# A change to a kernel

A Trainium2 kernel in raw Bass. Each change is traced through the code before it is run; then its result is given, and at the end why.

## The inputs

From the reference program:

~~~python
D_MODEL = 1024
BATCH = 1
SEQ = 512
DEPTH = 2
HEAD_DIM = 64
N_HEADS = D_MODEL // HEAD_DIM
ATTN_DIM = N_HEADS * HEAD_DIM
D_FF = 256 * ((8 * D_MODEL // 3 + 255) // 256)
ROPE_THETA = 10000.0
RMS_EPS = 1e-6
N_A_LAYERS = DEPTH // 2
N_B_LAYERS = DEPTH - N_A_LAYERS
MOBA_BLOCK = 256
MOBA_TOPK = 3
MOBA_Q_CHUNK = 16
DILATED_BRANCHES = ((128, 1), (512, 4), (2048, 16))
N_BRANCHES = len(DILATED_BRANCHES)
N_SUBLAYERS = 3
kernel_name = "yoco_moba_longnet_macaron_adaln"
_drawn_inputs = setup_inputs
def setup_inputs(seed: int = 0) -> dict:
    key = jax.random.key(seed)
    ks = jax.random.split(key, 17)
    D, F = D_MODEL, D_FF
    def w(k, shape, fan_in, gain=1.0):
        return jax.random.normal(k, shape, jnp.float32) * (gain * fan_in ** -0.5)
    def norm_gain(k, shape):
        return 1.0 + 0.05 * jax.random.normal(k, shape, jnp.float32)
    return {
        "x": jax.random.normal(ks[0], (BATCH, SEQ, D), jnp.float32),
        "c": jax.random.normal(ks[1], (BATCH, D), jnp.float32),
        "ada_w": w(ks[2], (DEPTH, D, N_SUBLAYERS * 3 * D), D, 0.5),
        "ada_b": 0.02 * jax.random.normal(ks[3], (DEPTH, N_SUBLAYERS * 3 * D), jnp.float32),
        "norm_g": norm_gain(ks[4], (DEPTH, N_SUBLAYERS, D)),
        "ffn_w_gate": w(ks[5], (DEPTH, 2, D, F), D),
        "ffn_w_up": w(ks[6], (DEPTH, 2, D, F), D),
        "ffn_w_down": w(ks[7], (DEPTH, 2, F, D), F),
        "moba_w_qkv": w(ks[8], (N_A_LAYERS, D, 3 * ATTN_DIM), D),
        "moba_w_o": w(ks[9], (N_A_LAYERS, ATTN_DIM, D), ATTN_DIM),
        "kv_ada_w": w(ks[10], (D, 2 * D), D, 0.5),
        "kv_ada_b": 0.02 * jax.random.normal(ks[11], (2 * D,), jnp.float32),
        "kv_norm_g": norm_gain(ks[12], (D,)),
        "kv_w": w(ks[13], (D, N_BRANCHES * 2 * ATTN_DIM), D),
        "dil_w_q": w(ks[14], (N_B_LAYERS, D, N_BRANCHES * ATTN_DIM), D),
        "dil_w_o": w(ks[15], (N_B_LAYERS, ATTN_DIM, D), ATTN_DIM),
        "final_g": norm_gain(ks[16], (D,)),
    }
def setup_inputs(seed=0):
    import zlib
    import numpy as np
    out = dict(_drawn_inputs(seed))
    spreads = {}
    factors = {'ada_b': 2.789, 'norm_g': 3.48, 'kv_ada_b': 8.0, 'kv_norm_g': 8.0}
    for name, (base, spread) in spreads.items():
        noise = np.random.default_rng([zlib.crc32(name.encode()), seed]).standard_normal(out[name].shape)
        drawn = base * np.exp(spread * noise) if base else spread * noise
        out[name] = __import__('jax').numpy.asarray(drawn.astype(out[name].dtype))
    for name, factor in factors.items():
        out[name] = (out[name] * factor).astype(out[name].dtype)
    return out
~~~

## The kernel

This version passes the check below. Parts that the changes do not touch are left out, as marked.

~~~python
from contextlib import ExitStack
import numpy as np
import concourse.bass as bass
from concourse import mybir
F32 = mybir.dt.float32
F32R = mybir.dt.float32r
BF16 = mybir.dt.bfloat16
ALU = mybir.AluOpType
ACT = mybir.ActivationFunctionType
P = 128
D = 1024
S = 512
F = 2816
HEADS = 16
# ... lines 15 to 19 left out
G = HEADS // 4
HALF = HD // 2
NB = 3
# ... lines 23 to 32 left out
UNIT0, PAIR0 = {}, {}
# ... lines 34 to 45 left out
FIRST_COLS = 2 * P
FIRST_ROWS = 4
# ... lines 48 to 53 left out
X_PARTS = 4
# ... lines 55 to 60 left out
STEPS, EARLY = 16, 4
# ... lines 62 to 65 left out
FIRST_SUBSTEPS = {"A": {0: (8,), 1: (9,)} | {step: SUBSTEPS["A"][step] for step in range(2, 14)},
                  "B": {step: (step + 10,) for step in range(14)}}
# ... lines 68 to 76 stand in the diff
OUT_FIRST = 4
OUT_AHEAD = ((0, (0, 1)), (0, (2, 3)), (1, (0, 1)), (1, (2, 3)))
LAG = {"A": 2, "B": 6}
SLOTS = {"A": 4, "B": 8}
ROWS = STEPS * G
# ... lines 82 to 88 left out
OUT_SUBSTEPS = {
# ... lines 90 to 95 left out
OUT_LOW = {layer: {step: n for step, n in high.items() if n < 9} for layer, high in OUT_HIGH.items()}
OUT_ADD = {"A": {0: 0, 1: 1, 6: 2, 7: 3, 10: 4, 13: 5, 17: 6, 19: 7}, "B": {1: 0, 2: 1, 11: 2, 12: 3, 15: 4, 17: 5, 21: 6, 23: 7}}
# ... lines 98 to 106 stand in the diff
NEXT_ROWS = ((0, 1), (2, 3), (4, 5), (6, 7))
LATE = ("mixA", "kv", "mixB")
LATE_SPLIT = {"mixA": {1: 2, 5: 3}, "kv": {1: 2, 5: 3}, "mixB": {1: 2, 4: 3}}
# ... lines 110 to 112 left out
def build(nc, x_t, c_col, ada_first, ada, ada_bias, gains, gate_up, down, mixa_w, kv_w, mixb_w, cos_t, sin_t,
          mask_a, mask_b, lanes_in, ident_in, out):
    with ExitStack() as ctx:
        def sem(name):
            return ctx.enter_context(nc.semaphore(name))
        def sb(stack, name, shape, dt=F32):
# ... lines 119 to 125 left out
        tmp = sb(ctx, "tmp", [P, 5, S])
# ... lines 127 to 158 left out
        with ExitStack() as mixer_space:
            cos = sb(mixer_space, "cos", [P, S])
            sin = sb(mixer_space, "sin", [P, S])
            rotated = sb(mixer_space, "rotated", [P, 2, S])
            rot_st = sb(mixer_space, "rot_st", [P, 2, 2, S], F32R)
            v_out = sb(mixer_space, "v_out", [P, 4, TT, 2, HD], F32R)
            q_st = sb(mixer_space, "q_st", [P, 2, NB, S], F32R)
            k_hi = sb(mixer_space, "k_hi", [P, 2, NB, S], F32R)
            k_lo = sb(mixer_space, "k_lo", [P, 2, NB, S], F32R)
# ... lines 168 to 205 left out
        pt_a = ((pt_hi[:], pt_lo[:]), (second_pt(q_st), second_pt(k_hi)))
        spare_slots = v_out[:].rearrange("p j t a d -> p (j t a d)")[:, 0:2 * S].rearrange("p (n s) -> p n s", n=2)
        def p_slot(layer, st):
            n = st % SLOTS[layer]
            return probs[:, n, :] if n < 6 else spare_slots[:, n - 6, :].bitcast(F32)
# ... lines 211 to 217 stand in the diff
        w_lo_done = [sem("w_lo_done0"), sem("w_lo_done1")]
        unit_used = sem("unit_used")
        pair_free = sem("pair_free")
# ... lines 221 to 240 left out
        xar_done, h_hi_done, h_lo_done = sem("xar_done"), sem("h_hi_done"), sem("h_lo_done")
        rope_done = sem("rope_done")
        q_stored, k_stored, v_stored = sem("q_stored"), sem("k_stored"), sem("v_stored")
        q_direct = sem("q_direct")
        q_landed, k_landed = sem("q_landed"), sem("k_landed")
        v_landed = [sem("v_landed0"), sem("v_landed1")]
        rot_hi_done, rot_lo_done = sem("rot_hi_done"), sem("rot_lo_done")
        v_hi_done = sem("v_hi_done")
        rb_kept_done = sem("rb_kept_done")
        def per_mixer(name):
            return {"A": sem(name + "_a"), "B": sem(name + "_b")}
        s_done, negmax_done, exp_done = per_mixer("s_done"), per_mixer("negmax_done"), per_mixer("exp_done")
# ... lines 253 to 265 left out
        carrier = sem("carrier")
# ... lines 267 to 278 left out
        def rope_before(name):
            return {"mixA": 0, "kv": 16, "mixB": 40}[name]
        def w_dma(sp, u, slot, src, first=False):
# ... lines 282 to 408 left out
            def spread():
                pe.wait_ge(diag_done, r + 1)
                nc.tensor.matmul(rb, ones[:], diag[:].rearrange("p t n -> p (t n)"),
                                 start=True, stop=True).then_inc(rb_done, 1)
# ... lines 413 to 443 left out
        def pe_pair(pe, u0, pair, bank, ks, in_hi, in_lo, k_ready=None, between=None):
# ... lines 445 to 536 left out
                elif TAIL_BANK[tile] == 4 or TAIL_BANK[tile] == 3 and layer == "B":
# ... lines 538 to 575 left out
        def pe_mixer(pe, name):
# ... lines 577 to 579 left out
            hd0, lag = 0 if is_a else HEADS, LAG[layer]
            def substep(g, n):
                pair, k = n // KT, n % KT
                unit = n // 4
# ... lines 584 to 586 left out
                if n % 4 == 0:
                    pe.wait_ge(w_lo_done[unit % 2], g * 6 + u0 + unit - unit % 2 + 2)
                if is_a:
                    bank = mixa_bank(g, pair)
                    if k == 0:
                        pe.wait_ge(pair_free, g * 3 + p0 + pair + 1)
# ... lines 593 to 598 left out
                else:
                    if n % 4 == 0:
                        pe.wait_ge(pair_free, g * 3 + p0 + pair + (1 if unit in (0, 2, 4) or first or second else 2))
                        if first and unit == 4:
                            pe.wait_ge(rb_kept_done, LATE.index("mixB") + 1)
# ... lines 604 to 615 left out
                elif n > 20 - 1 and not is_a and isinstance(g, int) and g == G - 1:
                    mm.then_inc(h_read, 1)
# ... lines 618 to 627 stand in the diff
                        pe.wait_ge(negmax_done["A"], st)
                    past = slice(0, (i + 1) * P)
                    nc.tensor.matmul(s_ps[:, past], q_st[:, 0, sl, tile], k_hi[:, 0, sl, past], start=True, stop=False)
                    nc.tensor.matmul(s_ps[:, past], q_st[:, 0, sl, tile], k_lo[:, 0, sl, past],
                                     start=False, stop=True).then_inc(s_done["A"], 1)
# ... lines 633 to 644 left out
                mm.then_inc(s_done["B"], 1)
# ... lines 646 to 716 left out
            def group(g, a, following):
# ... lines 718 to 726 left out
                wo = "wo" + layer
                def early(n):
                    if following is not None:
                        substep(following, n)
                    else:
                        pe_out_part(pe, wo, OUT_AHEAD[n])
                gemm = g is not None
                pre = FIRST_PRE[layer] if g == 1 else PRE[layer]
                steps = FIRST_SUBSTEPS[layer] if g == 1 else SUBSTEPS[layer]
                for n in range(EARLY, pre):
                    if gemm:
# ... lines 738 to 747 stand in the diff
            group(G - 1, G - 2, None)
            wo, a = "wo" + layer, G - 1
            for s in range(STEPS + lag + 2):
                subs = [lambda part=part: pe_out_part(pe, wo, part) for part in OUT_SUBSTEPS[layer].get(s, ())]
                begin(a * STEPS + s, subs[:1], subs[1:])
# ... lines 753 to 759 left out
        def ada_dma(sp, block, k, first=False):
# ... lines 761 to 764 left out
        def ada_add(dve, block, k):
# ... lines 766 to 773 left out
            else:
                dve.wait_ge(ada_added, adds_before(block) + k)
                nc.vector.scalar_tensor_tensor(out=ada_acc[:], in0=ada_raw[:, slot, :],
                                               scalar=c_act[:, k:k + 1], in1=ada_acc[:],
                                               op0=ALU.mult, op1=ALU.add).then_inc(ada_added, 1)
# ... lines 779 to 786 left out
        def first_add(dve, chunk, rows):
# ... lines 788 to 791 left out
            for r in rows:
                for v in FIRST_CHUNKS[chunk]:
                    acc, row = ada0[:, v, 0:FIRST_COLS], v % 2 * FIRST_ROWS + r
# ... lines 795 to 1041 left out
        def act_residual(act, name, u0, p0, ks, r, res, late=None):
# ... lines 1043 to 1072 left out
        def dve_residual(dve, name, u0, p0, ks, r, res, block, factor, col_n, ada_block=None, late=None):
# ... lines 1074 to 1080 left out
            def body(i, last):
                for b in range(2):
# ... lines 1083 to 1096 left out
                    for j in range(2):
# ... lines 1098 to 1100 left out
                        nc.vector.tensor_tensor(tmp[:, 2, :], tmp[:, 2, :], tmp[:, j, :],
                                                ALU.add).then_inc(sum_done, 1)
# ... lines 1103 to 1109 left out
        def act_ffn(act, f, r_next, late=None):
            name = f"ffn{f}"
            u0, p0 = UNIT0[name], PAIR0[name]
            def body(i, last=False):
                for b in range(2):
                    u, p = i * 4 + u0 + 2 * b, i * 2 + p0 + b
                    act.wait_ge(unit_used, u + 2)
                    act.wait_ge(pair_free, p + 1)
                    nc.scalar.activation(silu_g[:, b, :], ps[:, 2 * b, :], ACT.Silu).then_inc(silu_done, 1)
                    w_split_hi(act, u + 3, 1)
                    act.wait_ge(pair_free, p + 3)
                    t = i * 2 + b
                    t = slice(t, t + 1) if isinstance(t, int) else bass.ds(t, 1)
                    nc.scalar.copy(act_hi[:, t, :], prod[:, b:b + 1, :]).then_inc(act_hi_done, 1)
# ... lines 1124 to 1130 left out
            act_residual(act, name, u0 + 2 * FT, p0 + FT, DOWN_KS, r_next, (0, 2, 3, 5)[f], late)
        def dve_ffn(dve, f, r_next, block, col_n, late=None):
            name = f"ffn{f}"
# ... lines 1134 to 1140 stand in the diff
                space_free()
            def body(i, q0=None, block=None, summed=None):
                for b in range(2):
# ... lines 1144 to 1153 left out
                    nc.vector.tensor_tensor(prod[:, b, :], ps[:, 2 * b + 1, :], silu_g[:, b, :],
                                            ALU.mult).then_inc(pair_free, 1)
# ... lines 1156 to 1183 left out
        def sp_ffn(sp, f):
            u0 = UNIT0[f"ffn{f}"]
            block0 = ADA_IN_FFN.get(f)
            def body(i, q0=None, block=None, last=False):
                for b in range(2):
                    for kh in range(2):
                        src = down[f, 0] if last and b == 1 else gate_up[f, i * 2 + b + 1]
# ... lines 1191 to 1237 left out
        def rot_buffer(late):
            if late is None:
                return rot_st[:]
            return att[:, 4 - 4 * late:8 - 4 * late, :].bitcast(F32R).rearrange("p (a h) t -> p a h t", a=2)
        def rope_multiply(dve, x1, x2, rope_n, halves=(0, 1), early=False):
            if 0 in halves:
                dve.wait_ge(rope_done, rope_n)
            factors = ((x1, cos), (x2, sin), (x2, cos), (x1, sin))
            for half in halves:
                for n in (2 * half, 2 * half + 1):
                    src, table = factors[n]
                    op = nc.vector.tensor_tensor(tmp[:, n, :], ps[:, src, :], table[:], ALU.mult)
                if half == 0 and early:
# ... lines 1251 to 1257 stand in the diff
                    return views
                to, *of = views
                return (to.rearrange("p (t c l) -> p c t l", t=4, c=4),
                        *(v.rearrange("p (c t l) -> p c t l", t=4, c=4) for v in of))
            if late is not None:
                pool.wait_ge(late_rope, 2 * LATE.index(late) + 1)
            elif half_n is not None:
                pool.wait_ge(first_half, half_n)
            else:
# ... lines 1267 to 1272 stand in the diff
                pool.wait_ge(pair_free, pair + 3)
            nc.gpsimd.tensor_tensor(*operands(1), ALU.add).then_inc(rope_done, 1)
        def rot_high(act, n, busy, busy_n, late=None):
            if busy is None:
                for half in range(2):
                    act.wait_ge(rope_done, n * 2 + half + 1)
                    op = nc.scalar.copy(rot_buffer(late)[:, 0, half, :], rotated[:, half, :])
                op.then_inc(rot_hi_done, 1)
                return
            act.wait_ge(rope_done, n * 2 + 2)
            act.wait_ge(busy, busy_n)
            nc.scalar.copy(rot_buffer(late)[:, 0], rotated[:]).then_inc(rot_hi_done, 1)
        def rot_low(dve, n, late=None):
            st = rot_buffer(late)
            dve.wait_ge(rot_hi_done, n + 1)
            nc.vector.tensor_tensor(st[:, 1], rotated[:], st[:, 0].bitcast(F32),
                                    ALU.subtract).then_inc(rot_lo_done, 1)
        def rot_store(pool, n, dst, dst_sem, late=None):
            st = rot_buffer(late)
# ... lines 1292 to 1297 stand in the diff
            return ps[:, bank + half, :].rearrange("p (t j d) -> p t j d", t=2, j=4)
        def v_high(act, bank, n, used):
            act.wait_ge(unit_used, used)
            act.wait_ge(v_stored, n * 16)
            for half in range(2):
                nc.scalar.copy(v_part(half, 0), v_ps(bank, half)).then_inc(v_hi_done, 1)
        def v_low(dve, bank, n, halves=(0, 1)):
# ... lines 1305 to 1308 left out
            if 1 in halves:
                op.then_inc(pair_free, 1)
        def v_store(pool, pair, dst):
            pool.wait_ge(pair_free, pair + 3)
            pool.sem_inc(carrier, 1)
# ... lines 1314 to 1322 left out
        def act_kv(act, block):
            u0, n0 = UNIT0["kv"], rope_before("kv") // 2
# ... lines 1325 to 1336 stand in the diff
                    for q in range(2):
                        nc.scalar.copy(v_both_part(q, half, 0), v_both_ps(q, half)).then_inc(v_hi_done, 1)
            for i, rows in enumerate(NEXT_ROWS):
# ... lines 1340 to 1345 left out
        def dve_kv(dve, block, gain_row, col_n):
            u0, p0 = UNIT0["kv"], PAIR0["kv"]
            dve.wait_ge(tables_in, 16 * 3 + 32)
            n0 = rope_before("kv") // 2
            def body(i, first=False):
# ... lines 1351 to 1367 left out
                for half in range(2):
                    dve.wait_ge(v_hi_done, i * 4 + 8 + 2 * half + 2)
                    for q in range(2):
                        op = nc.vector.tensor_tensor(v_both_part(q, half, 1), v_both_ps(q, half),
                                                     v_both_part(q, half, 0).bitcast(F32), ALU.subtract)
                        if half == 1:
                            op.then_inc(pair_free, 1)
# ... lines 1375 to 1381 left out
        def pool_kv(pool):
            p0 = PAIR0["kv"]
            def body(i, first=False):
                for q in range(2):
# ... lines 1386 to 1392 stand in the diff
                    g, b = divmod(2 * i + q, NB)
# ... lines 1394 to 1409 left out
        def load_tables(sp, name):
            sp.wait_ge(unit_used, UNIT0[name])
            sp.wait_ge(sq_done, 8 * (ROUND[name] + 1))
            sp.wait_ge(ada_summed, {"mixA": 8, "kv": 14, "mixB": 20}[name])
# ... lines 1414 to 1416 left out
            if name == "mixA":
                sp.dma_start(m_a[:], mask_a).then_inc(tables_in, 16)
            if name == "mixB":
# ... lines 1420 to 1436 stand in the diff
        def head_weighed(sp, layer, a, j):
# ... lines 1438 to 1440 left out
            elif layer == "B":
# ... lines 1442 to 1453 stand in the diff
            head_weighed(sp, layer, a, j)
            if layer == "A":
                sp.dma_start(v_st[:, j % 2, 0].rearrange("p t a d -> p (t a d)").bitcast(F32),
                             dram_v["A"][a, j, :, 0, :]).then_inc(v_landed[j % 2], 16)
                return
            for c in range(4):
                sp.dma_start(v_st[32 * c:32 * c + 32, j % 2, 0].rearrange("p t a d -> p t (a d)").bitcast(F32),
                             dram_v["B"][a, j, :, 0, :].rearrange("(u l) (t n) -> l u t n", l=32, t=4)[:, :, c, :]
                             ).then_inc(v_landed[j % 2], 16)
            sp.dma_start(v_st[:, j % 2, 1:NB].rearrange("p b t a d -> p (b t a d)").bitcast(F32),
# ... lines 1464 to 1474 stand in the diff
                q_rows(sp, rot_st, rope_before("mixA") // 2 + 1, 0, q_landed)
                return
            if layer == "B" and j == 0:
# ... lines 1478 to 1486 stand in the diff
                return
            if j == 0:
                sp.wait_ge(q_stored, (a + 1) * 16)
            elif j == 1 and layer == "B":
                sp.wait_ge(q_stored, a * 48 + 64 + 48)
# ... lines 1492 to 1500 stand in the diff
                w_dma(sp, u0 + j, j % 2, weights[j])
            load_tables(sp, name)
            w_dma(sp, u0 + 3, 1, weights[3])
            def unit(g, j):
                w_dma(sp, g * 6 + u0 + j, j % 2, weights[g * 6 + j])
# ... lines 1506 to 1520 left out
            def group_b(g, a):
                if a is None:
# ... lines 1523 to 1526 left out
                    load_k(sp, "B", g, 1)
                    load_v(sp, "B", g, 1)
                    for j in range(6, 10):
                        unit(g, j)
# ... lines 1531 to 1547 stand in the diff
            group(0, None)
            for g in range(1, G):
                group(g, g - 1)
            a = G - 1
            def out_unit(n):
                w_dma(sp, u0 + n, n % 2, weights[n])
            def loads(j):
                load_k(sp, layer, a, j)
                load_q(sp, layer, a, j)
            if layer == "A":
# ... lines 1558 to 1563 left out
                out_unit(30)
                out_unit(31)
                loads(3)
                out_unit(32)
# ... lines 1568 to 1585 stand in the diff
            is_a, lag = layer == "A", LAG[layer]
            u0 = UNIT0[name]
            rope0 = rope_before(name) // 2
            def rot(g, pair):
                first = isinstance(g, int) and g == 0
                if first and pair < 2 or first and not is_a:
# ... lines 1592 to 1606 stand in the diff
                if is_a:
# ... lines 1608 to 1619 left out
            def round_pt(st):
                i = st % 4
                act.wait_ge(t_done[layer], st + 1)
                if is_a:
# ... lines 1624 to 1626 left out
                    src, dst = turned(st)[:, 0:i + 1, :], pt_a[h % 2][0][:, 0:i + 1, i, :]
                else:
                    first = 1 if i == 0 else 0
                    src, dst = turned(st)[:, first:4, :], pt_hi[:, i, first:4, :]
                nc.scalar.copy(dst, src).then_inc(pt_hi_done[layer], 1)
            def fold_copy(h):
                to, of = (slice(0, 64), slice(64, 128)) if h % 2 == 0 else (slice(64, 128), slice(0, 64))
# ... lines 1634 to 1636 left out
                nc.scalar.copy(folded[to, :], o_ps[of, :]).then_inc(fold_copied[layer], 1)
# ... lines 1638 to 1642 left out
            def collect(st):
                if (st - lag) % 4 == 1 and st - lag >= 5:
                    fold_copy((st - lag) // 4 - 1)
                if 0 <= st - lag < ROWS:
                    round_pt(st - lag)
# ... lines 1648 to 1716 left out
        def pool_out_in(pool, name, k):
            pool.wait_ge(h_hi_done, h_count(name) + k + 1)
            nc.gpsimd.tensor_tensor(classes(h_lo[:, k, :]), out_view(name)(att[:, k, :]),
                                    classes(h_hi[:, k, :].bitcast(F32)),
                                    ALU.subtract).then_inc(out_in_low, 1)
# ... lines 1722 to 1755 left out
        def dve_mixer(dve, name, g_block, col_n, stored):
# ... lines 1757 to 1782 left out
            def spread(h):
                dve.wait_ge(exp_done["B"], 8 * h + 8)
                for e in range(2):
                    nc.vector.tensor_tensor(spread_in[:, :, e], stats[:, h % 2, :, 1 - e, :].unsqueeze(3).to_broadcast([P, 2, 4, 4]),
                                            quadrant.unsqueeze(1).unsqueeze(1).to_broadcast([P, 2, 4, 4]),
                                            ALU.mult).then_inc(spread_ready, 1)
            def find_gap(h):
# ... lines 1790 to 1794 left out
                nc.vector.tensor_reduce(partner[:].rearrange("p s e y -> p (s e y)"),
                                        picked[:].rearrange("p k y x -> p (k y) x"),
                                        mybir.AxisListType.X, ALU.add).then_inc(exchanged, 1)
# ... lines 1798 to 1801 left out
            def joint_factor(h):
# ... lines 1803 to 1805 left out
                nc.vector.tensor_tensor(weight[:], weight[:], stats[:, h % 2, 1], ALU.add).then_inc(weight_done, 1)
                dve.wait_ge(weight_done, 2 * h + 2)
                nc.vector.reciprocal(factor_b[:, h % 2], weight[:]).then_inc(factor_done["B"], 1)
            def split_pt(st):
# ... lines 1810 to 1812 left out
                src = turned(st)[:, 0:i + 1, :] if is_a else turned(st)[:, first:4, :]
                hi, lo = (pt[:, 0:i + 1, i, :] if is_a else pt[:, i, first:4, :]
                          for pt in (pt_a[st // 4 % 2] if is_a else (pt_hi, pt_lo)))
                nc.vector.tensor_tensor(lo, src, hi.bitcast(F32), ALU.subtract).then_inc(pt_lo_done[layer], 1)
            def fold_add(h):
                rows = slice(0, 64) if h % 2 == 0 else slice(64, 128)
                dve.wait_ge(fold_copied[layer], h + 1)
                view = "p (t c l) -> p t c l"
                if is_a:
                    to, of = att[rows, h // 2, :], (o_ps[rows, :], folded[rows, :])
                else:
                    to = att[rows, h // 2, :].rearrange("p (c t l) -> p t c l", c=4, t=4)
                    of = (o_ps[rows, :].rearrange(view, t=4, c=4), folded[rows, :].rearrange(view, t=4, c=4))
# ... lines 1826 to 1831 stand in the diff
                    negated_max(st)
                if joins:
# ... lines 1834 to 1841 stand in the diff
                if 0 <= st - lag < ROWS:
                    split_pt(st - lag)
            def read_out(g, pair, half):
                dve.wait_ge(unit_used, g * 6 + u0 + 2 * pair + 2)
                if is_a and pair == 2:
                    v_low(dve, mixa_bank(g, pair), g, (half,))
                elif is_a:
                    bank = mixa_bank(g, pair)
                    rope_multiply(dve, bank, bank + 1, g * 4 + rope0 + 2 * pair, (half,),
                                  isinstance(g, int) and g == 0)
                else:
                    banks = 2 * pair % 3, (2 * pair + 1) % 3
                    if isinstance(g, int) and g == 0:
                        banks = FIRST_BANKS[2 * pair:2 * pair + 2]
# ... lines 1856 to 1861 stand in the diff
                        out = isinstance(g, int) and g * 6 + j >= 6 * G
                        w_split_lo(dve, g * 6 + u0 + j, j % 2, out_width(g * 6 + j - 6 * G) if out else UNIT)
# ... lines 1864 to 1890 left out
                if first:
                    read_out(g, 0, 0)
# ... lines 1893 to 1907 stand in the diff
            group(0, None, True, False, True)
            groups(dve, is_a, lambda g: group(g, g - 1, True, True, True))
            group(G - 1, G - 2, True, True, False)
            wo, a = "wo" + name[-1], G - 1
# ... lines 1912 to 1914 left out
            for s in range(STEPS + lag + 2):
                begin(a * STEPS + s)
                if s in OUT_IN[layer] and OUT_IN[layer][s] == OUT_BY_POOL:
# ... lines 1918 to 1926 stand in the diff
            p0, rope0, wo = PAIR0[name], rope_before(name), "wo" + layer
# ... lines 1928 to 1939 left out
            def begin(st):
                if is_a and 1 <= st <= ROWS:
                    scale(st - 1)
                if not is_a and 5 <= st < ROWS + 5:
                    scale(st - 5)
            def add(g, pair):
# ... lines 1946 to 1952 stand in the diff
                    return
                n = g * (2 if is_a else 3) + rope0 // 2 + pair
# ... lines 1955 to 1988 stand in the diff
                if s in POOL_IN[layer]:
                    pool_out_in(pool, wo, POOL_IN[layer][s])
                begin((G - 1) * STEPS + s)
            w_split_lo(pool, UNIT0[wo] + 9, 1)
        block = ctx.enter_context(nc.Block())
        @block.sync
        def _(sp):
            sp.dma_start(c_in[:], c_col).then_inc(c_landed, 16)
            for n in range(X_PARTS):
                part = slice(n * KT // X_PARTS, (n + 1) * KT // X_PARTS)
                sp.dma_start(x[:, part, :], x_t[:, part, :]).then_inc(x_in[n], 16)
# ... lines 2000 to 2133 left out
    row = np.arange(P)
# ... lines 2135 to 2143 left out
    row = np.arange(P)
# ... lines 2145 to 2201 left out
    first = ada[:, :2 * D].reshape(2, FIRST_ROWS, P, 2, KT, P).transpose(4, 0, 2, 1, 3, 5)
# ... lines 2203 to 2231 left out
~~~

## The check

Each version is built for the chip and then run in the instruction-level simulator with its race detector on. The run must end, and the outputs must be finite and agree with the reference within bounds. A version can fail by a data race, a semaphore race, a deadlock, NaN or inf, wrong values, a read of memory that it has not written, or a refusal by the build. The simulator fills memory that was never written with NaN and refuses most reads of bytes that still belong to an earlier tile. The race detector takes semaphore waits and drains, with what follows from them, as order. Queue order serves between TensorE's matmuls and transposes, except in the row-tile case below; on another engine it does not order a compute instruction's write after an earlier compute instruction's read, whatever the distance. It also counts as data races, when nothing orders them, two engines on one PSUM bank and 32-partition quadrant, reads included; two matmuls from different row tiles of one tiling mode into one bank and quadrant; and two Pool instructions in which different Q7 cores both read or both write the same 16 partitions, the cores being counted from each operand's start partition. A wait on an engine's compute instruction covers its earlier compute instructions. Most reads of SBUF or PSUM bytes last written under another tensor's name are refused, padding included.

## Change 1, to the kernel above

~~~diff
--- before.py
+++ after.py
@@ -68,9 +68,9 @@
 SPLIT_HI = {0: 3, 2: 4, 5: 5, 9: 6, 13: 7}
 SPLIT_LO = {1: 3, 3: 4, 6: 5, 10: 6, 15: 7}
 READ_OUT = {"mixA": {1: ((0, 0),), 2: ((0, 1),), 7: ((1, 0),), 8: ((1, 1),), 15: ((2, 0), (2, 1))},
-            "mixB": {1: ((0, 0),), 2: ((0, 1),), 7: ((1, 0),), 8: ((1, 1),), 14: ((2, 0), (2, 1))}}
-ROT_HI = {"mixA": {4: 0, 10: 1}, "mixB": {4: 0, 10: 1, 15: 2}}
-ROT_LO = {"mixA": {5: 0, 11: 1}, "mixB": {5: 0, 11: 1, 15: 2}}
+            "mixB": {0: ((0, 0),), 1: ((0, 1),), 6: ((1, 0),), 7: ((1, 1),), 14: ((2, 0), (2, 1))}}
+ROT_HI = {"mixA": {4: 0, 10: 1}, "mixB": {3: 0, 9: 1, 15: 2}}
+ROT_LO = {"mixA": {5: 0, 11: 1}, "mixB": {4: 0, 10: 1, 15: 2}}
 X_FIRST = {"ffn0": 0, "woA": 4, "ffn1": 12, "ffn2": 16, "woB": 20, "ffn3": 28}
 OUT_K = 6
 OUT_N = OUT_K * P
@@ -98,9 +98,9 @@
 OUT_IN = {"A": {4: 5, 12: 6}, "B": {0: 4, 8: 5, 16: 6}}
 POOL_ROWS = (0, 1, 2, 3, 4, 6)
 POOL_IN = {"A": {13: 6}, "B": {0: 4, 17: 6}}
-POOL_IN_AHEAD = {"mixA": {11: (0,), 12: (1,), 13: (2,), 14: (3,), 15: (4,)}, "mixB": {12: (0, 1), 13: (2,), 14: (3,)}}
+POOL_IN_AHEAD = {"mixA": {11: (0,), 12: (1,), 13: (2,), 14: (3,), 15: (4,)}, "mixB": {11: (0,), 12: (1,), 13: (2,), 15: (3,)}}
 OUT_BY_POOL = 5
-OUT_IN_AHEAD = {"mixA": {10: (0,), 11: (1,), 12: (2,), 13: (3,), 14: (4,)}, "mixB": {11: (0, 1), 12: (2,), 13: (3,)}}
+OUT_IN_AHEAD = {"mixA": {10: (0,), 11: (1,), 12: (2,), 13: (3,), 14: (4,)}, "mixB": {10: (0,), 11: (1,), 12: (2,), 13: (3,)}}
 TAIL_BANK = (2, 0, 1, 3, 4, 6, 5, 2)
 WARM_SUM = {"mixA": 10, "ffn1": 17, "kv": 10, "mixB": 10, "ffn3": 17, "final": 13}
 WARM_ROOT, WARM_NORM = 6, 12
@@ -211,7 +211,7 @@
         def scratch(name, shape):
             return nc.dram_tensor(name, shape, F32, kind="Internal").ap()
         dram_q = {"A": scratch("qa", (G, P, 4, 1, S)), "B": scratch("qb", (G, P, 4, NB, S))}
-        dram_k = {"A": scratch("ka", (G, P, 4, 1, S)), "B": scratch("kb", (G, P, 4, NB, S))}
+        dram_k = {"A": scratch("ka", (G, 2, P, 2, 2, 1, S)), "B": scratch("kb", (G, 2, P, 2, 2, NB, S))}
         dram_v = {"A": scratch("va", (G, 4, P, 1, TT * 2 * HD)), "B": scratch("vb", (G, 4, P, NB, TT * 2 * HD))}
         w_landed = [sem("w_landed0"), sem("w_landed1")]
         w_hi_done = sem("w_hi_done")
@@ -618,10 +618,10 @@
             def score(st):
                 h, i, sl = st // 4, st % 4, st // 4 % 2
                 if i == 0:
-                    pe.wait_ge(k_landed, 128 * (hd0 + h) + 128)
-                    pe.wait_ge(q_landed, 64 * (hd0 + h) + 64)
+                    pe.wait_ge(k_landed, 32 * (hd0 + h) + 32)
+                    pe.wait_ge(q_landed, 16 * (hd0 + h) + 16)
                     if h % 4 == 0 and not is_a:
-                        pe.wait_ge(q_direct, h // 4 * 64 + 128)
+                        pe.wait_ge(q_direct, h // 4 * 16 + 32)
                 tile, s_ps = slice(i * P, (i + 1) * P), scores(layer, st)
                 if is_a:
                     if st >= 1:
@@ -738,10 +738,11 @@
                         substep(g, n)
                 for s in range(STEPS):
                     subs = [lambda n=n: substep(g, n) for n in steps.get(s, ())] if gemm else []
-                    if s == 15:
-                        subs.insert(0, lambda: early(0))
+                    ahead = s - (15 if is_a or following is None else 14)
+                    if ahead >= 0:
+                        subs.insert(0, lambda: early(ahead))
                     begin(a * STEPS + s, subs[:1], subs[1:])
-                for n in range(1, EARLY):
+                for n in range(ahead + 1, EARLY):
                     early(n)
             group(0, None, 1)
             groups(pe, is_a, lambda g: group(g, g - 1, g + 1))
@@ -1134,7 +1135,7 @@
             u0, p0 = UNIT0[name], PAIR0[name]
             block0 = ADA_IN_FFN.get(f)
             def space_free():
-                dve.wait_ge(k_stored, 16 * (4 if f == 1 else 16))
+                dve.wait_ge(k_stored, 64 * (4 if f == 1 else 16))
                 dve.wait_ge(v_stored, 16 * (4 if f == 1 else 16))
                 dve.wait_ge(q_stored, 16 * (16 if f == 3 else 4))
             if f == 3:
@@ -1251,7 +1252,7 @@
                     op.then_inc(first_half, 1)
             if 1 in halves:
                 op.then_inc(pair_free, 1)
-        def rope_add(pool, pair, n, late=None, half_n=None, chunks=False):
+        def rope_add(pool, pair, n, late=None, half_n=None, chunks=False, halves=2):
             def operands(half):
                 views = rotated[:, half, :], tmp[:, 2 * half, :], tmp[:, 2 * half + 1, :]
                 if not chunks:
@@ -1267,6 +1268,8 @@
                 pool.wait_ge(pair_free, pair + 3)
             pool.wait_ge(rot_lo_done, n)
             nc.gpsimd.tensor_tensor(*operands(0), ALU.subtract).then_inc(rope_done, 1)
+            if halves == 1:
+                return
             if late is not None:
                 pool.wait_ge(late_rope, 2 * LATE.index(late) + 2)
             elif half_n is not None:
@@ -1292,6 +1295,13 @@
             pool.wait_ge(rot_lo_done, n + 1)
             pool.sem_inc(carrier, 1)
             pool.dma_start(dst, st.rearrange("p a h t -> p (a h) t").bitcast(F32)).then_inc(dst_sem, 16)
+        def k_store(pool, n, dst, late=None):
+            st = rot_buffer(late)
+            pool.wait_ge(rot_lo_done, n + 1)
+            for copy in range(2):
+                for part in range(2):
+                    pool.sem_inc(carrier, 1)
+                    pool.dma_start(dst[part, :, copy], st[:, part].bitcast(F32)).then_inc(k_stored, 16)
         def v_part(half, part):
             return v_out[:, :, 2 * half:2 * half + 2, part, :].rearrange("p j t d -> p t j d")
         def v_ps(bank, half):
@@ -1325,12 +1335,12 @@
             def body(i, first=False):
                 if first:
                     w_split_hi(act, i * 8 + u0 + 5, 1)
-                    rot_high(act, n0, k_stored, 64)
+                    rot_high(act, n0, k_stored, 256)
                 for j in range(6 if first else 2, 10):
                     w_split_hi(act, i * 8 + u0 + j, j % 2)
                     if j in (4, 6):
                         n = j // 2 - 2
-                        rot_high(act, i * 2 + n + n0, k_stored, i * 32 + 16 * n + 64)
+                        rot_high(act, i * 2 + n + n0, k_stored, i * 128 + 64 * n + 256)
                 act.wait_ge(unit_used, i * 8 + u0 + 8)
                 act.wait_ge(v_stored, i * 32 + 64)
                 for half in range(2):
@@ -1386,7 +1396,7 @@
                     n = i * 2 + q + rope_before("kv") // 2
                     rope_add(pool, i * 4 + p0 + q, n, "kv" if first and q == 0 else None, chunks=(2 * i + q) % NB == 0)
                     g, b = divmod(2 * i + q, NB)
-                    rot_store(pool, n, dram_k["B"][g, :, :, b, :], k_stored)
+                    k_store(pool, n, dram_k["B"][g, :, :, :, :, b, :])
                 for q in range(2):
                     pool.wait_ge(pair_free, i * 4 + p0 + 2 + q + 3)
                     pool.sem_inc(carrier, 1)
@@ -1420,17 +1430,20 @@
                 sp.dma_start(m_b[:], mask_b).then_inc(tables_in, 16)
                 sp.dma_start(lanes[:], lanes_in).then_inc(tables_in, 16)
         TABLES = {"mixA": 48, "kv": 80, "mixB": 144}
-        def load_rows(sp, tile, dram, a, j, copy, part, half, landed, n_b=None):
-            n_b = dram.shape[3] if n_b is None else n_b
-            row = 64 * copy + 32 * half
-            to = tile[row:row + 32, 0, j % 2:j % 2 + 1, :] if dram.shape[3] == 1 else tile[row:row + 32, j % 2, 0:n_b, :]
-            sp.dma_start(to.rearrange("p b t -> p (b t)").bitcast(F32),
-                         dram[a, 32 * j:32 * j + 32, 2 * part + half, 0:n_b, :]
-                         .rearrange("p b t -> p (b t)")).then_inc(landed, 16)
+        def load_head(sp, tile, src, j, landed):
+            to = tile[:, 0, j % 2:j % 2 + 1, :] if src.shape[1] == 1 else tile[:, j % 2]
+            sp.dma_start(to.bitcast(F32), src).then_inc(landed, 16)
+        def load_q_head(sp, layer, a, j, n_b=None):
+            rows = dram_q[layer][a, 32 * j:32 * j + 32].rearrange("p f b t -> (p f) b t")
+            if layer == "A":
+                sp.dma_start(q_st[:, 0, j % 2, :].bitcast(F32), rows[:, 0, :]).then_inc(q_landed, 16)
+                return
+            n_b = NB if n_b is None else n_b
+            sp.dma_start(q_st[:, j % 2, 0:n_b, :].bitcast(F32), rows[:, 0:n_b, :]).then_inc(q_landed, 16)
         def head_scored(sp, layer, a, j):
             h = 4 * a + j
-            if h >= (1 if layer == "A" else 2):
-                sp.wait_ge(s_done[layer], 4 * (h - 1) + 1)
+            if h >= 2:
+                sp.wait_ge(s_done[layer], 4 * (h - 1))
             elif layer == "B":
                 sp.wait_ge(s_done["A"], ROWS - 4 + 4 * h)
                 sp.wait_ge(pv_done["A"], HEADS)
@@ -1442,12 +1455,11 @@
                 sp.wait_ge(pv_done["A"], HEADS - 1 + h)
         def load_k(sp, layer, a, j):
             if j == 0:
-                sp.wait_ge(k_stored, (a + 1) * 16 if layer == "A" else 16 * 16)
+                sp.wait_ge(k_stored, (a + 1) * 64 if layer == "A" else 16 * 64)
             head_scored(sp, layer, a, j)
-            for half in range(2):
-                for part, tile in enumerate((k_hi, k_lo)):
-                    for copy in range(2):
-                        load_rows(sp, tile, dram_k[layer], a, j, copy, part, half, k_landed)
+            for part, tile in enumerate((k_hi, k_lo)):
+                load_head(sp, tile, dram_k[layer][a, part, 32 * j:32 * j + 32].rearrange("p c h b t -> (p c h) b t"),
+                          j, k_landed)
         def load_v(sp, layer, a, j):
             if j == 0:
                 sp.wait_ge(v_stored, (a + 1) * 16 if layer == "A" else 16 * 16)
@@ -1464,11 +1476,8 @@
                          dram_v["B"][a, j, :, 1:NB, :].rearrange("p b n -> p (b n)")).then_inc(v_landed[j % 2], 16)
         def q_rows(sp, src, n, b, landed):
             sp.wait_ge(rot_lo_done, n + 1)
-            for part in range(2):
-                for half in range(2):
-                    row = 64 * part + 32 * half
-                    sp.dma_start(q_st[row:row + 32, 0, b, :].bitcast(F32),
-                                 src[0:32, part, half, :].bitcast(F32)).then_inc(landed, 16)
+            sp.dma_start(q_st[:, 0, b, :].bitcast(F32),
+                         src[0:32].rearrange("p a h t -> p (a h) t").bitcast(F32)).then_inc(landed, 16)
         def load_q(sp, layer, a, j):
             first = isinstance(a, int) and a == 0 and j == 0
             if layer == "A" and first:
@@ -1478,9 +1487,7 @@
                 direct = (1, 2) if first else (2,)
                 sp.wait_ge(q_stored, a * 48 + 64 + 48 - 16 * len(direct))
                 head_scored(sp, layer, a, j)
-                for half in range(2):
-                    for part in range(2):
-                        load_rows(sp, q_st, dram_q[layer], a, j, part, part, half, q_landed, 3 - len(direct))
+                load_q_head(sp, layer, a, j, NB - len(direct))
                 for b in direct:
                     q_rows(sp, rot_buffer(ROT_LATE[b] if first else None),
                            a * 3 + rope_before("mixB") // 2 + b, b, q_direct)
@@ -1492,9 +1499,7 @@
             elif j == 1 and isinstance(a, int) and a == 0:
                 sp.wait_ge(q_stored, 16)
             head_scored(sp, layer, a, j)
-            for half in range(2):
-                for part in range(2):
-                    load_rows(sp, q_st, dram_q[layer], a, j, part, part, half, q_landed)
+            load_q_head(sp, layer, a, j)
         def sp_mixer(sp, name, weights):
             layer, u0 = name[-1], UNIT0[name]
             for j in range(3):
@@ -1531,17 +1536,20 @@
                     load_q(sp, "B", g, 0)
                     return
                 unit(g, 4)
-                for j in range(3):
-                    if a > 0 or j > 0:
-                        load_k(sp, "B", a, j + 1)
-                    load_q(sp, "B", a, j + 1)
-                    if j == 0:
-                        unit(g, 5)
-                    if a > 0 or j > 1:
-                        load_v(sp, "B", a, j)
-                    unit(g, 6 + j)
+                if a > 0:
+                    load_k(sp, "B", a, 1)
+                    load_v(sp, "B", a - 1, 3)
+                load_q(sp, "B", a, 1)
+                unit(g, 5)
+                unit(g, 6)
+                for j in (2, 3):
+                    load_k(sp, "B", a, j)
+                    load_q(sp, "B", a, j)
+                    if a > 0:
+                        load_v(sp, "B", a, j - 2)
+                    unit(g, 5 + j)
+                load_v(sp, "B", a, 2)
                 load_k(sp, "B", g, 0)
-                load_v(sp, "B", a, 3)
                 unit(g, 9)
                 load_q(sp, "B", g, 0)
             group = group_a if layer == "A" else group_b
@@ -1568,18 +1576,20 @@
                 load_v(sp, "A", a, 3)
                 out_unit(33)
                 return
-            loads(1)
+            load_k(sp, "B", a, 1)
+            load_v(sp, "B", a - 1, 3)
+            load_q(sp, "B", a, 1)
+            out_unit(28)
+            out_unit(29)
+            loads(2)
             load_v(sp, "B", a, 0)
-            loads(2)
+            loads(3)
             load_v(sp, "B", a, 1)
-            out_unit(28)
-            loads(3)
-            out_unit(29)
+            out_unit(30)
             load_v(sp, "B", a, 2)
-            out_unit(30)
             out_unit(31)
+            out_unit(32)
             load_v(sp, "B", a, 3)
-            out_unit(32)
             out_unit(33)
         def act_mixer(act, name):
             layer = name[-1]
@@ -1592,15 +1602,15 @@
                     rot_high(act, rope0 + pair, None, 0, ROT_LATE[pair])
                     return
                 if is_a and isinstance(g, int) and g == 1 and pair == 0:
-                    act.wait_ge(q_landed, 64)
+                    act.wait_ge(q_landed, 16)
                     rot_high(act, g * 2, q_stored, 16)
                     return
                 if is_a:
-                    n, busy, busy_n = g * 2 + pair, (k_stored, q_stored)[pair], g * 16 + 16 * pair
+                    n, busy, busy_n = g * 2 + pair, (k_stored, q_stored)[pair], (g * 64, g * 16 + 16)[pair]
                 else:
                     n, busy, busy_n = g * 3 + rope0 + pair, q_stored, g * 48 + 64 + 16 * pair
                     if pair == 0 and not (isinstance(g, int) and g == 0):
-                        act.wait_ge(q_direct, g * 64 + 64)
+                        act.wait_ge(q_direct, g * 16 + 16)
                 rot_high(act, n, busy, busy_n)
             def exp(st):
                 slot, h, i = p_slot(layer, st), st // 4, st % 4
@@ -1826,6 +1836,8 @@
                 nc.vector.tensor_tensor(to, *of, ALU.add).then_inc(att_done[layer], 1)
             def begin(st):
                 joins = not is_a and st % 4 == 1 and 5 <= st <= ROWS + 1
+                if not is_a and st % 4 == 0 and 4 <= st <= ROWS:
+                    spread(st // 4 - 1)
                 if joins:
                     find_gap(st // 4 - 1)
                 if st < ROWS:
@@ -1834,8 +1846,7 @@
                     joint_factor(st // 4 - 1)
                 if is_a and 1 <= st <= ROWS:
                     invert(st - 1)
-                if not is_a and st % 4 == 0 and 4 <= st <= ROWS:
-                    spread(st // 4 - 1)
+                collect(st - 1)
             def collect(st):
                 if (st - lag) % 4 == 1 and st - lag >= 5:
                     fold_add((st - lag) // 4 - 1)
@@ -1856,6 +1867,9 @@
                     rope_multiply(dve, *banks, g * 6 + rope0 + 2 * pair, (half,), isinstance(g, int) and g == 0)
             def rot_n(g, pair):
                 return g * (2 if is_a else 3) + rope0 // 2 + pair
+            def rope_add_last(dve, g):
+                dve.wait_ge(pair_free, g * 3 + PAIR0[name] + 2 + 3)
+                nc.vector.tensor_tensor(rotated[:, 1, :], tmp[:, 2, :], tmp[:, 3, :], ALU.add).then_inc(rope_done, 1)
             def group(g, a, gemm, attend, early):
                 def split(j):
                     if gemm:
@@ -1893,15 +1907,15 @@
                     read_out(g, 0, 1)
                 for s in range(STEPS):
                     begin(a * STEPS + s)
+                    if gemm and s == 15 and s in ROT_LO[name]:
+                        rot_low(dve, rot_n(g, ROT_LO[name][s]))
                     if s in SPLIT_LO:
                         split(SPLIT_LO[s])
-                    halves = READ_OUT[name].get(s, ()) if gemm and not (first and s <= 2) else ()
-                    for pair, half in halves[:1]:
+                    for pair, half in READ_OUT[name].get(s, ()) if gemm and not (first and s <= 2) else ():
                         read_out(g, pair, half)
-                    collect(a * STEPS + s)
-                    for pair, half in halves[1:]:
-                        read_out(g, pair, half)
-                    if gemm and s in ROT_LO[name]:
+                        if not is_a and pair == 2 and half == 1:
+                            rope_add_last(dve, g)
+                    if gemm and s != 15 and s in ROT_LO[name]:
                         rot_low(dve, rot_n(g, ROT_LO[name][s]))
                 if early:
                     split(8)
@@ -1918,9 +1932,9 @@
                     dve_out_in(dve, wo, OUT_BY_POOL)
                 if s in OUT_ADD[layer]:
                     dve_out_add(dve, wo, OUT_ADD[layer][s])
-                collect(a * STEPS + s)
                 if s in OUT_LOW[layer]:
                     dve_out_low(dve, wo, OUT_LOW[layer][s])
+            collect(a * STEPS + STEPS + lag + 1)
         def pool_mixer(pool, name):
             layer = name[-1]
             is_a, lag = layer == "A", LAG[layer]
@@ -1946,7 +1960,8 @@
                 n = g * (2 if is_a else 3) + rope0 // 2 + pair
                 first = g == 0
                 rope_add(pool, g * 3 + p0 + pair, n, name if pair == 0 and first else None,
-                         (1 if is_a else 1 + pair) if pair > 0 and first else None, chunks=not is_a and pair == 0)
+                         (1 if is_a else 1 + pair) if pair > 0 and first else None, chunks=not is_a and pair == 0,
+                         halves=1 if not is_a and pair == 2 and g > 0 else 2)
             def store(g, pair):
                 if is_a and pair == 2:
                     v_store(pool, g * 3 + p0 + 2, dram_v["A"][g, :, :, 0, :])
@@ -1955,34 +1970,34 @@
                 late = ROT_LATE[pair] if g == 0 else None
                 if not is_a:
                     if pair == 2:
-                        pool.wait_ge(q_direct, g * 64 + 128)
+                        pool.wait_ge(q_direct, g * 16 + 32)
                     if pair == 1 and g == 0:
                         pool.wait_ge(q_stored, 64 + 16)
                     rot_store(pool, n, dram_q["B"][g, :, :, pair, :], q_stored, late)
                 elif g == 0:
                     if pair == 0:
-                        rot_store(pool, n, dram_k["A"][g, :, :, 0, :], k_stored, late)
+                        k_store(pool, n, dram_k["A"][g, :, :, :, :, 0, :], late)
                 elif pair == 0:
                     rot_store(pool, n, dram_q["A"][g, :, :, 0, :], q_stored)
                 else:
-                    rot_store(pool, n, dram_k["A"][g, :, :, 0, :], k_stored)
+                    k_store(pool, n, dram_k["A"][g, :, :, :, :, 0, :])
             for pair in range(3):
                 if not (is_a and pair == 2):
                     add(0, pair)
                 store(0, pair)
             if is_a:
-                pool.wait_ge(k_landed, 128)
+                pool.wait_ge(k_landed, 32)
                 rot_store(pool, rope0 // 2 + 1, dram_q["A"][0, :, :, 0, :], q_stored)
-            adds = {2: 0, 8: 1} if is_a else {2: 0, 8: 1, 14: 2}
+            adds = {2: 0, 8: 1} if is_a else {1: 0, 7: 1, 14: 2}
             stores = {5: 0, 11: 1, 15: 2}
             for g in range(1, G):
                 for s in range(STEPS):
+                    if g == G - 1:
+                        for k in POOL_IN_AHEAD[name].get(s, ()):
+                            pool_out_in(pool, wo, k)
                     begin((g - 1) * STEPS + s)
                     if s in adds:
                         add(g, adds[s])
-                    if g == G - 1:
-                        for k in POOL_IN_AHEAD[name].get(s, ()):
-                            pool_out_in(pool, wo, k)
                     if s in stores:
                         store(g, stores[s])
             for s in range(STEPS + lag + 2):
~~~

### Trace

1. Hunks in order, facts only.
 - READ_OUT, ROT_HI, ROT_LO for mixB move one step earlier, except pair 2. POOL_IN_AHEAD and OUT_IN_AHEAD for mixB are spread over more steps.
 - `dram_k` becomes (G, 2, P, 2, 2, NB or 1, S): part, row, copy, half.
 - `score`: the waits become k_landed 32 per head, q_landed 16 per head, and q_direct 16 per direct row.
 - `group` on PE: where another group follows, mixB runs early(0) and early(1) at steps 14 and 15.
 - `space_free`: k_stored counts 64 per store.
 - `rope_add` gains `halves`; `k_store` is new, with four DMAs per store.
 - kv: rot_high counts and the new store.
 - `load_head`, `load_q_head`, `q_rows`: one DMA each over 128 partitions. `head_scored` takes a new condition and a lower value.
 - SP order of group_b and of the mixB tail.
 - ACT: the `rot` waits are rescaled.
 - DVE: `spread` moves to the start of `begin`, `collect` goes inside `begin`, and `rope_add_last` is new.
 - Pool: the halves argument, k_store, new add steps, pool_out_in before `begin`.

2. Shapes of the K path. `k_store` writes `dst[part, :, copy]`, which is (P, 2, S), from `st[:, part]`, also (P, 2, S). The load takes `dram_k[layer][a, part, 32 * j:32 * j + 32]`, (32, 2, 2, nb, S), as rows 4p + 2c + h, which is 128 rows of uniform stride. For layer B the target `tile[:, j % 2]` is [128, 3, S] and the source is (128, 3, S). For A both are (128, 1, S). The SBUF partition stays in dim 0.

3. Do Q and K agree on the contraction row? `load_q_head` flattens (32, 4) to 4p + f with f = 2·part + half. K has 4p + 2·copy + half. Each Q row of either part therefore meets the K half of the same p, and both parts of K are multiplied in by the k_hi and k_lo matmuls. `q_rows` copies [32, 4, S] into [128, S] in the same flat order, with equal element counts. The values are consistent.

4. K store counts. Each k_store adds 4·16 = 64. Mixer A makes four stores, 256. kv's first rot_high waits k_stored 256; the next wait i·128 + 64n + 256. Layer B loads wait 16·64 = 1024, which is 4 stores of A plus 12 of kv. ACT for A waits g·64 at pair 1 or 0 of group g, when g stores have been made. `space_free` has 64·4 and 64·16. All agree.

5. Q counts. q_direct: the first group has two direct rows, 32, and each later group has one. PE waits h//4·16 + 32: 32, 48, 64, 80. ACT at g waits g·16 + 16: 32 for g = 1, which is the total after group 0. Pool's pair 2 at g waits g·16 + 32, 32 at g = 0. These agree.

6. `rope_add_last`: DVE writes `rotated[:, 1, :]`, which DVE's own rot_low of pair 1 read at step 10. Queue order does not protect that write. The wait `dve.wait_ge(pair_free, g * 3 + PAIR0[name] + 2 + 3)` has the target Pool uses for the same pair, and `rope_multiply` raises pair_free on DVE after rot_low. A wait on an engine's compute instruction covers its earlier compute instructions, so this closes. It also covers the products in `tmp`. ACT's read was already waited for by rot_low through rot_hi_done. rope_done gets one increment from Pool and one from DVE, and ACT waits for both at n·2 + 2.

7. Buffer reuse under `head_scored`. Head h uses slot h % 2, last read by head h−2, whose four scores end at s_done 4·(h−1). The new wait is exactly `sp.wait_ge(s_done[layer], 4 * (h - 1))`. Overwriting k_hi, k_lo and q_st is ordered. Data reuse closes here.

8. The old wait was 4·(h−1) + 1, and for A it applied from h = 1, although slot 1 had no earlier head. What did the extra score give? The first score of head h−1 follows PE's wait for head h−1's k_landed and q_landed. So, before, wherever that wait applied, every K and Q load of head h−1 had been waited for before any K or Q load of head h was issued. With the new value, head h−1's loads may be in flight when head h's are issued.

9. Does that matter for the semaphores? k_landed and q_landed are single semaphores, unlike `v_landed`, which has one per parity. Take mixB's tail with a = 3, so heads 12 to 15 and hd0 = 16. SP issues load_k(1) for head 13 after s_done ≥ 48, then load_v, load_q(1), out_unit 28 and 29, then loads(2) for head 14 after s_done ≥ 52. The value 52 means only that head 12 is scored. PE at st = 52 waits `k_landed` ≥ 32·29 + 32 = 960. Nothing in `head_scored` says head 13's two DMAs have landed when head 14's start adding to the same semaphore. The value 960 can then be reached by 16 of head 13 and 16 of head 14. The Trainium skill's DMA page says this of two DMAs in flight on one semaphore: a wait can pass before the earlier one has fully landed, and completion is not FIFO per issuing engine.

10. Could another SP wait restore the order? In group_b: load_k(a, 2), load_q(a, 2), load_v(a, 0), unit(g, 7), then load_k(a, 3). The last waits s_done 16a + 8, reached when head 4a+1 is scored. Head 4a+2's landing is asked for by PE only at st = 16a + 8. Unit 7 reuses slot 1 after unit 5; DVE's SPLIT_LO puts unit 5 at step 6, which would require at most st = 16a + 6 scored. load_v(a, 0) waits on older weighed heads. None requires head 4a+2's k_landed. The exact waits of w_dma are left out, but the scheduled split steps fall before st = 16a + 8. In the tail, loads(2), load_v(a, 0), loads(3) stand with no weight unit between them, so head 14 and head 15 overlap plainly. q_landed has the same exposure.

11. For A, head 1 has no score wait at all. The order of `group_a` is left out, so that case is not relied on.

12. SP order and deadlock. load_v(a−1, 3) now follows load_k(a, 1), which needs s_done 16a, reached in the previous group. Its values are needed for pv with lag 6, near st = 16a + 6, so PE is not blocked earlier by this order. load_v(a, 2) needs head 4a's pv, near st = 16a + 10, before head 4a+4 is due. No cycle appears in the printed lines.

13. DVE `collect(st - 1)` at the end of `begin`, with one closing `collect(a * STEPS + STEPS + lag + 1)`, covers each st once. PE's `early(ahead)` is called at once inside `begin`, so the late-bound name is harmless; after the loop `ahead` is 1 or 0 and the range goes on from there.

14. Weighing. Layouts, store counts, slot reuse and the DVE add hold. What fails is the lowered `head_scored` value: it still protects the buffers but no longer separates successive heads' increments on k_landed and q_landed. A wait there can be met by different increments on any schedule the detector considers. Stale data could follow, but the semaphore race should be met first. The remaining doubt is whether an unseen SP wait restores the order, and the tail's printed lines leave little room for one. The forecast is a semaphore race.

Verdict before the run: it fails with a semaphore race (chance of passing: 20 in 100).

### Result

The version failed with a semaphore race.

~~~text
SemaphoreRace: SP (I-371) increments semaphore 167:k_landed from 32 to 48 and is not ordered after Pool (I-7843)'s wait for it >= 32, which can be met by SP (I-363) (incremented it to 16), SP (I-364) (incremented it to 32) and also by SP (I-364) (incremented it to 32) and this update: on hardware the wait may pass after either.
~~~

## Trying a fix

Step 8 found it, including the dropped wait for A's head 1, which step 11 set aside. SP's I-363 and I-364 are head 0's K loads; I-371 is likely head 1's. Pool's `pool.wait_ge(k_landed, 32)` shows it first. Restoring `head_scored`'s bound orders k_landed and q_landed alike.

~~~diff
--- before.py
+++ after.py
@@ -1443,6 +1443,6 @@
         def head_scored(sp, layer, a, j):
             h = 4 * a + j
-            if h >= 2:
-                sp.wait_ge(s_done[layer], 4 * (h - 1))
+            if h >= (1 if layer == "A" else 2):
+                sp.wait_ge(s_done[layer], 4 * (h - 1) + 1)
             elif layer == "B":
                 sp.wait_ge(s_done["A"], ROWS - 4 + 4 * h)
~~~

The first score of head h−1 follows PE's waits for that head's K and Q, so head h's increments follow everything Pool or PE counted. Score 4(h−1) uses only loads issued earlier on SP, so no cycle appears in the printed order. The one-DMA loads and the new order stay. The remaining risk is a fault hidden behind this one, in the moved `collect`, the mixB tail or the left-out waits; a pass is more likely than not. Chance of passing: 73 in 100.

The patched version passed the check.

The run confirms that the restored bound clears the simulator's race; the patched version was not run on a chip. It cures the fault and gives up the lowered wait: from head 2 on, the K and Q loads wait for one score more again, and A's head 1 waits too. The condition and the value were restored together, so no run shows whether the lowered value alone would race. The forecast's rule does not reach B's heads 0 and 1, which take `elif layer == "B"` and wait for A's scores. That I-371 is head 1's rests on left-out lines.

## Why change 1 failed

A wait on a shared count for the full total of the increments it counts is sound when each uncounted increment is ordered after that wait or after the increments it counted. Before the change, the extra score in `head_scored` supplied that order; slot reuse alone does not. A chip would be exposed too: PE waits on the same count before scoring, so stale keys are possible; this was not run.

The trace in hindsight. Steps 8 and 9 decided it, and they hold. The pair worked through was heads 13 and 14 of mixB; the message names a layer A wait, Pool's for 32. Step 11 set that case aside because "The order of `group_a` is left out", yet the printed `if h >= 2:` and Pool's printed wait for 32 already showed the exposure, bar an unseen SP wait. Step 14 lays the failure to the lowered value alone; for A's head 1 it was the new condition `if h >= 2:` that removed the wait. Step 4 puts ACT's wait for g·64 "at pair 1 or 0"; the tuples indexed by `pair` put it at pair 0 only, and pair 1 waits on `q_stored`.

Step 10 rested partly on the left-out lines of `w_dma`. The result settles that no unseen wait orders I-371; it does not settle the layer B pairs of steps 9 and 10, which the message does not name. The patched version, which leaves the other hunks alone, passes with the work of steps 6, 12 and 13 in place, though no run tested those hunks alone. The `q_landed` exposure named in step 10 is not in the message; the restored bound covers it as well, since `load_q` also calls `head_scored`.

To carry over. When a wait before a DMA is lowered to what buffer reuse needs, or dropped, check whether it also kept that DMA's increments apart from an earlier DMA's on a shared semaphore, for every engine that waits on the count.
